# A change to a kernel

A Trainium2 kernel in Tile for eight cores. Each change is traced through the code before it is run; then its result is given, and at the end why.

## The inputs

From the reference program:

~~~python
D_MODEL = 2048
BATCH = 1
SEQ = 512
DEPTH = 1
PLE_DIM = 256
MIX_WIDTH = D_MODEL
LRU_WIDTH = MIX_WIDTH // 2
LRU_BLOCKS = 16
LRU_BLOCK_DIM = LRU_WIDTH // LRU_BLOCKS
CONV_WIDTH = 4
LRU_C = 8.0
HEAD_DIM = 64
N_HEADS = (MIX_WIDTH - LRU_WIDTH) // HEAD_DIM
N_KV = 4
HEADS_PER_KV = N_HEADS // N_KV
KV_W = N_KV * HEAD_DIM
CMP_LEN = 32
CMP_STRIDE = 16
CMP_HIDDEN = 256
SEL_BLOCK = 64
N_SELECT = 16
N_LOCAL_FORCED = 2
WINDOW = 512
Q_BLOCK = 128
SEL_Q_CHUNK = 32
N_BUCKETS = 32
MAX_DISTANCE = 128
D_FF = 4 * D_MODEL
NORM_EPS = 1e-6
NEG_INF = -1e30
FORCE_SCORE = 1e4
IN_SIZES = (LRU_WIDTH, LRU_WIDTH, N_HEADS * HEAD_DIM, KV_W, KV_W, KV_W, KV_W, KV_W, KV_W, 3 * N_HEADS)
IN_DIM = sum(IN_SIZES)
SPLIT_POINTS = tuple(int(v) for v in np.cumsum(IN_SIZES)[:-1])
kernel_name = "hymba_rglru_nsa_hybrid_layer"
~~~

The reference program's inputs, by name, type and shape, before any split over the cores:

~~~text
x: bfloat16 [1, 512, 2048]
p: bfloat16 [1, 1, 512, 256]
norm_mix_pre: bfloat16 [1, 2048]
norm_mix_post: bfloat16 [1, 2048]
norm_mlp_pre: bfloat16 [1, 2048]
norm_mlp_post: bfloat16 [1, 2048]
w_in: bfloat16 [1, 2048, 4656]
conv_w: bfloat16 [1, 4, 1024]
conv_b: bfloat16 [1, 1024]
lru_wa: bfloat16 [1, 16, 64, 64]
lru_ba: bfloat16 [1, 16, 64]
lru_wx: bfloat16 [1, 16, 64, 64]
lru_bx: bfloat16 [1, 16, 64]
lru_lambda: bfloat16 [1, 1024]
cmp_pe_k: bfloat16 [1, 32, 64]
cmp_w1_k: bfloat16 [1, 2048, 256]
cmp_w2_k: bfloat16 [1, 256, 64]
cmp_pe_v: bfloat16 [1, 32, 64]
cmp_w1_v: bfloat16 [1, 2048, 256]
cmp_w2_v: bfloat16 [1, 256, 64]
rel_bias: bfloat16 [32, 16]
gnorm_lru: bfloat16 [1, 1024]
gnorm_nsa: bfloat16 [1, 1024]
w_out: bfloat16 [1, 2048, 2048]
mlp_w1: bfloat16 [1, 2048, 8192]
mlp_w2: bfloat16 [1, 8192, 2048]
ple_gate: bfloat16 [1, 2048, 2048]
ple_proj: bfloat16 [1, 256, 2048]
~~~

## The kernel

This version passes the check below.

~~~python
import math
import numpy as np
import ml_dtypes
import concourse.bass as bass
import concourse.tile as tile
from concourse.libnrt import PhysicalAddress, get_dma_mask_from_physical, logical_to_physical_core_id
from concourse import mybir
BF = mybir.dt.bfloat16
I32 = mybir.dt.int32
ET = mybir.EngineType
F32 = mybir.dt.float32
ALU = mybir.AluOpType
AF = mybir.ActivationFunctionType
AX = mybir.AxisListType
S = 512
D = 2048
KT = 16
NB = 32
EPS = 1e-6
NEG = -1e30
GC = 0.7978845608028654
RADIX = 16
NREV = 992
def input_shard_spec():
    c8 = ("core_a", "core_b", "hbm")
    return {
        "norm_mix_post": (None, c8),
        "norm_mlp_pre": (None, c8),
        "norm_mlp_post": (None, c8),
        "conv_w": (None, None, c8),
        "conv_b": (None, c8),
        "lru_wa": (None, c8, None, None),
        "lru_ba": (None, c8, None),
        "lru_wx": (None, c8, None, None),
        "lru_bx": (None, c8, None),
        "lru_lambda": (None, c8),
        "rel_bias": (None, c8),
        "gnorm_lru": (None, c8),
        "gnorm_nsa": (None, c8),
        "w_out": (None, None, c8),
        "mlp_w1": (None, None, c8),
        "mlp_w2": (None, None, c8),
        "ple_gate": (None, None, c8),
        "ple_proj": (None, None, c8),
    }
def _bucket(n):
    if n < 16:
        return n
    v = 16 + int(math.log(n / 16.0) / math.log(8.0) * 16)
    return min(v, 31)
def _onehot_col(dist):
    col = np.zeros(33, np.float32)
    if dist < 0:
        col[32] = 1.0
        return col
    b = _bucket(dist)
    col[b] += 1.0
    col[31] -= 1.0
    return col
def _consts():
    a = np.zeros((33, 383), np.float32)
    for j in range(383):
        a[:, j] = _onehot_col(480 - (225 + j))
    b = np.zeros((33, NREV), np.float32)
    for i in range(NREV):
        res, quo = i % 16, i // 16
        b[:, res * 62 + quo] = _onehot_col(480 - i)
    oh = np.concatenate([a, b], 1).astype(ml_dtypes.bfloat16)
    m = np.zeros((128, 3, 128), np.float32)
    for i in range(128):
        m[i, 0, i] = 1.0
        m[i, 1, 127 - i] = 1.0
        m[i, 2, (i + 64) % 128] = 1.0
    f = np.zeros((128, 2), np.float32)
    f[:, 0] = (np.arange(128) >= 31)
    return oh, m.reshape(128, 384).astype(ml_dtypes.bfloat16), f
def kernel(tc, ins, outs):
    nc = tc.nc
    V, A, G, T_, SP = nc.vector, nc.scalar, nc.gpsimd, nc.tensor, nc.sync
    out = outs[0][0]
    pid = SP.partition_id()
    grp = SP.snap(pid // 2)
    par = SP.snap(pid % 2)
    vgrp = V.snap(V.partition_id() // 2)
    oh_np, m_np, f_np = _consts()
    oh_d = nc.inline_tensor(oh_np, name="c_onehot")
    m_d = nc.inline_tensor(m_np, name="c_perms")
    f_d = nc.inline_tensor(f_np, name="c_f32")
    NV = 383 + NREV
    vec_d = nc.dram_tensor("vec_scratch", [2, NV], BF)
    from contextlib import ExitStack
    es = ExitStack()
    with es:
        def pool(name, bufs=1):
            return es.enter_context(tc.sbuf_pool(name=name, bufs=bufs))
        cst = pool("cst")
        R1, R2, R3, R4, R5, R6 = (pool(f"R{i}") for i in range(1, 7))
        wk = pool("wk")
        rot = pool("rot", 2)
        psA = es.enter_context(tc.psum_pool(name="psA", bufs=2))
        psS = es.enter_context(tc.psum_pool(name="psS", bufs=4))
        psO = es.enter_context(tc.psum_pool(name="psO", bufs=2))
        es.enter_context(tc.manual_schedule(engines={ET.PE, ET.Activation, ET.DVE, ET.Pool, ET.SP}))
        def mm(shape, name="mm"):
            return psA.tile(shape, F32, tag="mm", name=name)
        def after(dma, ins):
            tc.add_manual_dep(dma.ins, ins.ins.name,
                              mybir.DependencyInfo(mybir.DependencyClass.Sync, mybir.DependencyReason.DATA),
                              reason="load order")
        xst = [R1.tile([128, 4, 512], BF, offset=4096 * i, name=f"xst{i}") for i in range(4)]
        xT = [R1.tile([128, 4, S], BF, offset=16384 + 4096 * i, name=f"xT{i}") for i in range(4)]
        wu = [R2.tile([128, 8, 128], BF, offset=2048 * i, name=f"wu{i}") for i in range(2)]
        wgz = [R2.tile([128, 8, 128], BF, offset=4096 + 2048 * i, name=f"wgz{i}") for i in range(2)]
        cols = [("a", 256, 128), ("q", 384, 128), ("v", 640, 134)]
        wz = {}
        for nm, o, w in cols:
            wz[nm] = R2.tile([128, KT, w], BF, offset=o * KT * 2, name="wz_" + nm)
        cw1 = R2.tile([128, 32, 256], BF, offset=24832, name="cw1")
        oh = R3.tile([33, NV], BF, offset=0, name="oh")
        vrow = R3.tile([2, NV], BF, offset=2752, name="vrow")
        pst = cst.tile([128, 4, 256], BF, name="pst")
        wout = R6.tile([128, KT, 256], BF, offset=0, name="wout")
        wproj = cst.tile([128, 2, 256], BF, name="wproj")
        yl = R5.tile([128, 8, S], BF, offset=0, name="yl")
        yn = [R5.tile([128, 8, 256], BF, offset=8192 + 4096 * i, name=f"yn{i}") for i in range(2)]
        perm = cst.tile([128, 3, 128], BF, name="perm")
        ident, jrev, pswap = perm[:, 0, :], perm[:, 1, :], perm[:, 2, :]
        cf = cst.tile([128, 2], F32, name="cf")
        ones_f = cst.tile([128, 128], BF, name="ones_f")
        ones_b = cst.tile([128, 1], BF, name="ones_b")
        vst = cst.tile([32, 128], BF, name="vst")
        tab = cst.tile([33, 2], BF, name="tab")
        wab = cst.tile([128, 2, 128], BF, name="wab")
        qz = wk.tile([128, 4, S], BF, name="qz")
        vst0 = cst.tile([16, 128], BF, name="vst0")
        vst1 = cst.tile([3, 128], BF, name="vst1")
        hn = cst.tile([128, 4], F32, name="hn")
        vtok = wk.tile([128, 2, 4, 65], BF, name="vtok")
        V.memset(vtok[:], 1.0)
        vcs = wk.tile([32, 65], BF, name="vcs")
        V.memset(vcs[:], 1.0)
        V.memset(tab[32:33, :], NEG)
        V.memset(vst[:], 0.0)
        V.memset(wab[:], 0.0)
        V.memset(ones_f[:], 1.0)
        V.memset(ones_b[:], 1.0)
        up = wk.tile([128, S + 3], F32, name="up")
        V.memset(up[:, 0:3], 0.0)
        kcT = wk.tile([128, 31], BF, name="kcT")
        V.memset(kcT[:], 0.0)
        sel = cst.tile([128, 2, 32], BF, name="sel")
        kS = wk.tile([128, S], BF, name="kS")
        kW = wk.tile([128, S], BF, name="kW")
        xv = ins["x"][0].rearrange("(t p) c -> p t c", p=128)
        win = ins["w_in"][0].rearrange("(k p) c -> p k c", p=128)
        inflight = []
        def ld(out_, in_, us, dep=None):
            d = SP.dma_start(out=out_, in_=in_)
            tot = 0.0
            for prev, u in reversed(inflight):
                if tot >= 2.5:
                    after(d, prev)
                    break
                tot += u
            inflight.append((d, us))
            if dep is not None:
                after(d, dep)
            return d
        def ldw(nm, dst0, col, w):
            ld(wz[nm][:, :, dst0:dst0 + w], win[:, :, bass.ds(col, w)], 2.9 if w == 128 else 1.4)
        wabst = cst.tile([128, 2, 64], BF, name="wabst")
        pest = cst.tile([32, 128], BF, name="pest")
        SP.dma_start(out=perm[:].rearrange("p a b -> p (a b)"), in_=m_d[:, :])
        SP.dma_start(out=vst0[:, :], in_=ins["norm_mix_pre"][0].rearrange("(a b) -> a b", b=128))
        SP.dma_start(out=xst[0][:], in_=xv[:, :, 0:512])
        SP.dma_start(out=vst[0:4, :], in_=ins["conv_w"][0])
        SP.dma_start(out=wu[0][:], in_=win[:, 0:8, bass.ds(pid * 128, 128)])
        SP.dma_start(out=xst[1][:], in_=xv[:, :, 512:1024])
        SP.dma_start(out=tab[0:32, :], in_=ins["rel_bias"][:, :])
        ld(xst[2][:], xv[:, :, 1024:1536], 1.6)
        ld(wgz[0][:], win[:, 0:8, bass.ds(pid * 128 + 1024, 128)], 1.4)
        ld(xst[3][:], xv[:, :, 1536:2048], 1.6)
        ld(oh[:], oh_d[:, :], 0.3)
        ld(wu[1][:], win[:, 8:16, bass.ds(pid * 128, 128)], 1.4)
        ld(wgz[1][:], win[:, 8:16, bass.ds(pid * 128 + 1024, 128)], 1.4)
        G.dma_start(out=vst[4:5, :], in_=ins["conv_b"][:, :])
        G.dma_start(out=vst[7:8, :], in_=ins["lru_lambda"][:, :])
        G.dma_start(out=vst[5:6, :], in_=ins["lru_ba"][0].rearrange("(o a) b -> o (a b)", o=1))
        G.dma_start(out=vst[6:7, :], in_=ins["lru_bx"][0].rearrange("(o a) b -> o (a b)", o=1))
        for j, nm in enumerate(("lru_wa", "lru_wx")):
            G.dma_start(out=wabst[:, j, :], in_=ins[nm][0].rearrange("b i j -> (b i) j"))
        G.dma_start(out=vst[8:9, :], in_=ins["gnorm_lru"][:, :])
        G.dma_start(out=pest[:, 0:64], in_=ins["cmp_pe_v"][0])
        G.dma_start(out=pest[:, 64:128], in_=ins["cmp_pe_k"][0])
        G.dma_start(out=vst1[0:1, :], in_=ins["gnorm_nsa"][:, :])
        G.dma_start(out=vst1[1:3, :], in_=ins["norm_mlp_pre"][0].rearrange("(a b) -> a b", b=128))
        G.dma_start(out=cf[:], in_=f_d[:, :])
        G.memset(qz[:], 0.0)
        G.memset(kS[64:128], 0.0)
        G.memset(kW[0:64], 0.0)
        for k_, r in ((kS, 64), (kS, 96), (kW, 0), (kW, 32)):
            G.memset(k_[r:r + 1], 1.0)
        G.memset(hn[:], -0.5)
        c16 = cst.tile([128, 1], F32, name="c16")
        G.memset(c16[:], 0.0625)
        G.tensor_copy(sel[:], ident[:, 0:2].unsqueeze(2).to_broadcast([128, 2, 32]))
        ldw("a", 0, grp * 64 + 3584 - par * 256, 64)
        ldw("a", 64, grp * 64 + 3072 + par * 1024, 64)
        ldw("q", 0, pid * 128 + 2048, 128)
        ldw("v", 0, grp * 64 + 3840, 64)
        ldw("v", 64, grp * 64 + 4352, 64)
        ldw("v", 128, pid * 6 + 4608, 6)
        for m in range(2):
            for j, nm in enumerate(("cmp_w1_v", "cmp_w1_k")):
                ld(cw1[j * 64:(j + 1) * 64, m * 16:(m + 1) * 16, :],
                   ins[nm][0].rearrange("(l d) h -> d l h", d=64)[:, m * 16:(m + 1) * 16], 1.6)
        cw2 = cst.tile([128, 2, 2, 64], BF, name="cw2")
        ld(cw2[:, 0], ins["cmp_w2_k"][0].rearrange("(m p) d -> p m d", p=128), 0.2)
        ld(cw2[:, 1], ins["cmp_w2_v"][0].rearrange("(m p) d -> p m d", p=128), 0.2)
        base = vec_d[:, :]
        def dram_ap(off, dims):
            return bass.AP(tensor=base.tensor, offset=off, ap=dims)
        bz = cst.tile([128, 2, 256], BF, name="bz")
        bc = cst.tile([128, 2, 56], BF, name="bc")
        gpre = cst.tile([128, 16], F32, name="gpre")
        pt = psS.tile([128, 8, 128], BF, tag="s", name="tpv")
        T_.transpose(pt[:, 0, 0:16], vst0[:, :], ident[0:16, 0:16])
        V.tensor_copy(gpre[:], pt[:, 0, 0:16])
        def bias_rows():
            o = 0
            while o < NV:
                n = min(512, NV - o)
                pv = psS.tile([128, S], F32, tag="s", name="pv")
                T_.matmul(pv[0:2, 0:n], tab[:], oh[:, o:o + n], start=True, stop=True)
                A.copy(vrow[:, o:o + n], pv[0:2, 0:n])
                o += n
        ssx = cst.tile([128, 16], F32, name="ssx")
        def u_mm(c, ps, w):
            for kk in range(4):
                k = c * 4 + kk
                T_.matmul(ps[:], w[k // 8][:, k % 8, :], xT[c][:, kk, :], start=(k == 0), stop=(k == KT - 1))
        vec = cst.tile([128, 16], F32, name="vec")
        peT = cst.tile([128, 32], BF, name="peT")
        cvw, cvb = vec[:, 0:4], vec[:, 4:5]
        gl, gn, gmlp = vec[:, 8:9], vec[:, 9:10], vec[:, 10:12]
        lv = cst.tile([128, 8], F32, name="lv")
        bah, bxh, c1h, c1 = lv[:, 0:1], lv[:, 1:2], lv[:, 2:3], lv[:, 3:4]
        def small_vectors():
            pt = psS.tile([128, 8, 128], BF, tag="s", name="tpv2")
            T_.transpose(pt[:, 0, 0:32], vst[:, :], ident[0:32, 0:32])
            V.tensor_copy(vec[:, 0:9], pt[:, 0, 0:9])
            V.tensor_scalar(out=lv[:, 4:5], in0=vec[:, 7:8], scalar1=-1.0, scalar2=None, op0=ALU.mult)
            V.tensor_scalar(out=lv[:, 0:2], in0=vec[:, 5:7], scalar1=0.5, scalar2=None, op0=ALU.mult)
            V.tensor_tensor(out=lv[:, 5:6], in0=lv[:, 4:5], in1=vec[:, 7:8], op=ALU.min)
            for j in range(2):
                for b in range(2):
                    V.tensor_copy(wab[b * 64:(b + 1) * 64, j, b * 64:(b + 1) * 64], wabst[b * 64:(b + 1) * 64, j, :])
        def rstd(dst, src, n, nm):
            sh = list(src.shape)
            v = rot.tile(sh, F32, tag="nv", name=nm + "_v")
            V.tensor_scalar(out=v[:], in0=src, scalar1=1.0 / n, scalar2=EPS, op0=ALU.mult, op1=ALU.add)
            G.tensor_tensor(out=dst, in0=v[:], in1=hn[:, 0:sh[1]], op=ALU.pow)
        def x_stats(c):
            for t in range(4):
                junk = rot.tile([128, 512], BF, tag="junk2", name="junk")
                acc = ssx[:, t * 4 + c:t * 4 + c + 1]
                if t == 3 and c < 3:
                    V.scalar_tensor_tensor(out=junk[:], in0=xst[c][:, t, :], scalar=1.0, in1=xst[c][:, t, :],
                                           op0=ALU.mult, op1=ALU.mult, accum_out=acc)
                else:
                    A.activation(junk[:], xst[c][:, t, :], AF.Square, accum_out=acc)
        def x_trans(c):
            for kk in range(4):
                k = c * 4 + kk
                pt = psS.tile([128, 8, 128], BF, tag="s", name="tpx")
                for t in range(4):
                    T_.transpose(pt[:, t, :], xst[c][:, t, kk * 128:(kk + 1) * 128], ident)
                V.tensor_scalar(out=xT[c][:, kk, :], in0=pt[:, 0:4].rearrange("p a b -> p (a b)"),
                                scalar1=gpre[:, k:k + 1], scalar2=None, op0=ALU.mult)
        s4 = cst.tile([128, 4], F32, name="s4")
        rx = cst.tile([128, 4], F32, name="rx")
        dg = wk.tile([128, 2, 4, 128], BF, name="dg")
        rxp = wk.tile([128, 4], BF, name="rxp")
        rxd = wk.tile([128, 2, 4], F32, name="rxd")
        Rx = cst.tile([128, S], F32, name="Rx")
        wflat = vtok[:].rearrange("p a b c -> p (a b c)")
        pg = mm([128, S], "pg")
        for _ in range(5):
            T_.matmul(pg[:], wflat[:, 0:128], wflat[:, 0:S], start=True, stop=True)
        x_trans(0); x_stats(0)
        pu = mm([128, S], "pu")
        u_mm(0, pu, wu)
        for _ in range(2):
            T_.matmul(pg[:], wflat[:, 0:128], wflat[:, 0:S], start=True, stop=True)
        x_trans(1); x_stats(1)
        u_mm(1, pu, wu)
        x_trans(2); x_stats(2)
        u_mm(0, pg, wgz)
        x_trans(3); x_stats(3)
        V.reduce_sum(s4[:], ssx[:].rearrange("p (t c) -> p t c", t=4), axis=AX.X)
        rstd(rx[:], s4[:], D, "rx")
        u_mm(1, pg, wgz)
        small_vectors()
        A.activation(lv[:, 6:7], lv[:, 5:6], AF.Exp)
        A.activation(lv[:, 7:8], lv[:, 6:7], AF.Ln, bias=1.0)
        bias_rows()
        G.dma_start(out=vec_d[:, :], in_=vrow[:])
        V.tensor_copy(rxp[:], rx[:])
        V.tensor_copy(rxd[:, 0], rxp[:])
        V.tensor_tensor(out=rxd[:, 1], in0=rx[:], in1=rxd[:, 0], op=ALU.subtract)
        for t in range(4):
            for r in range(2):
                V.tensor_scalar(out=dg[:, r, t, :], in0=ident, scalar1=rxd[:, r, t:t + 1], scalar2=None, op0=ALU.mult)
        u_mm(2, pu, wu); u_mm(2, pg, wgz)
        pr = psS.tile([128, S], F32, tag="s", name="pr")
        for r in range(2):
            T_.matmul(pr[:], ones_f[:], dg[:, r].rearrange("p a b -> p (a b)"), start=(r == 0), stop=(r == 1))
        A.copy(Rx[:], pr[:])
        u_mm(3, pu, wu); u_mm(3, pg, wgz)
        def zmm(nm, name, spare=False, ps=None, ks=range(KT)):
            if ps is None:
                ps = psS.tile([128, S], F32, tag="s", name=name) if spare else mm([128, S], name)
            for k in ks:
                T_.matmul(ps[:], wz[nm][:, k, :], xT[k // 4][:, k % 4, :], start=(k == 0), stop=(k == KT - 1))
            return ps
        groups = [list(range(8))]
        def gather(cc, sem, dst, src, pat):
            inc = cc.remote_dma_broadcast_einops(dst, src, remote_sem=sem, repeat=pat)
            cc.wait_inc(sem, inc, acquire=[dst])
        P3 = "R p f -> S p R f"
        V.tensor_tensor(out=up[:, 3:], in0=pu[:], in1=Rx[:], op=ALU.mult)
        za = zmm("a", "za", True)
        xc = R1.tile([128, S], F32, offset=2048, name="xc")
        V.tensor_scalar(out=xc[:], in0=up[:, 3:], scalar1=cvw[:, 3:4], scalar2=cvb, op0=ALU.mult, op1=ALU.add)
        V.scalar_tensor_tensor(out=lv[:, 5:6], in0=lv[:, 4:5], scalar=0.0, in1=lv[:, 7:8], op0=ALU.max, op1=ALU.add)
        for j in range(3):
            V.scalar_tensor_tensor(out=xc[:], in0=up[:, j:j + S], scalar=cvw[:, j:j + 1], in1=xc[:],
                                   op0=ALU.mult, op1=ALU.add)
        xcb = wk.tile([128, S], BF, name="xcb")
        V.tensor_copy(xcb[:], xc[:])
        pq = zmm("q", "pq", ks=range(6))
        p_r = psS.tile([128, S], F32, tag="s", name="p_r")
        T_.matmul(p_r[:], wab[:, 0, :], xcb[:], start=True, stop=True)
        p_i = psS.tile([128, S], F32, tag="s", name="p_i")
        T_.matmul(p_i[:], wab[:, 1, :], xcb[:], start=True, stop=True)
        gz = R1.tile([128, S], F32, offset=4096, name="gz")
        V.tensor_tensor(out=gz[:], in0=pg[:], in1=Rx[:], op=ALU.mult)
        V.tensor_scalar(out=lv[:, 2:3], in0=lv[:, 5:6], scalar1=-4.0, scalar2=None, op0=ALU.mult)
        V.tensor_scalar(out=lv[:, 3:4], in0=lv[:, 5:6], scalar1=-8.0, scalar2=None, op0=ALU.mult)
        zab = wk.tile([128, S], BF, name="zab")
        V.tensor_tensor(out=zab[:], in0=za[:], in1=Rx[:], op=ALU.mult)
        zs = R4.tile([128, 8, S], BF, offset=0, name="zs")
        with tc.collective(replica_groups=groups, sems=1, shared_outs=[zs[:]], stream="kv") as ca:
            gather(ca, ca.sems[0], zs[:], zab[:], P3)
        G.dma_start(out=bz[:], in_=dram_ap(0, [[1, 128], [NV, 2], [1, 256]]))
        for a in range(8):
            G.dma_start(out=bc[a * 16:(a + 1) * 16, :, 0:55], in_=dram_ap(383 + a, [[62, 16], [NV, 2], [1, 55]]))
        tr = R1.tile([128, S], F32, offset=6144, name="tr")
        A.activation(tr[:], p_r[:], AF.Tanh, scale=0.5, bias=bah)
        ti = R1.tile([128, S], F32, offset=8192, name="ti")
        A.activation(ti[:], p_i[:], AF.Tanh, scale=0.5, bias=bxh)
        g2 = R1.tile([128, S], F32, offset=10240, name="g2")
        A.activation(g2[:], gz[:], AF.Square)
        la = R1.tile([128, S], F32, offset=12288, name="la")
        A.activation(la[:], tr[:], AF.Exp, scale=c1h, bias=c1h)
        A.activation(tr[:], tr[:], AF.Exp, scale=c1, bias=c1)
        pt = psS.tile([128, 8, 128], BF, tag="s", name="tpv3")
        T_.transpose(pt[:, 0, 0:32], pest[:, :], ident[0:32, 0:32])
        T_.transpose(pt[:, 1, 0:3], vst1[:, :], ident[0:3, 0:3])
        zmm("q", "pq", ps=pq, ks=range(6, KT))
        V.tensor_copy(peT[:], pt[:, 0, 0:32])
        V.tensor_copy(vec[:, 9:12], pt[:, 1, 0:3])
        V.tensor_scalar(out=g2[:], in0=g2[:], scalar1=0.044715, scalar2=1.0, op0=ALU.mult, op1=ALU.add)
        V.scalar_tensor_tensor(out=ti[:], in0=ti[:], scalar=1.0, in1=xc[:], op0=ALU.add, op1=ALU.mult)
        V.tensor_tensor(out=g2[:], in0=g2[:], in1=gz[:], op=ALU.mult)
        A.activation(g2[:], g2[:], AF.Tanh, scale=GC)
        V.tensor_scalar(out=tr[:], in0=tr[:], scalar1=1.0 - 2.0 ** -24, scalar2=-1.0, op0=ALU.min, op1=ALU.mult)
        A.activation(tr[:], tr[:], AF.Sqrt, scale=0.0625, bias=c16[:])
        qsb = wk.tile([128, S], BF, name="qsb")
        V.scalar_tensor_tensor(out=qsb[:], in0=pq[:], scalar=0.125, in1=Rx[:], op0=ALU.mult, op1=ALU.mult)
        sg = wk.tile([128, 4, 6], F32, name="sg")
        rxh = wk.tile([128, 4], F32, name="rxh")
        V.tensor_scalar(out=rxh[:], in0=rx[:], scalar1=0.5, scalar2=None, op0=ALU.mult)
        pvs = {}
        def v_mm(t):
            pv = mm([128, S], "pvt") if t < 2 else psS.tile([128, S], F32, tag="s", name="pvt")
            pvs[t] = pv
            for k in range(KT):
                T_.matmul(pv[:, 0:134], xT[k // 4][:, k % 4, t * 128:(t + 1) * 128], wz["v"][:, k, :],
                          start=(k == 0), stop=(k == KT - 1))
        def v_ev(t):
            pv = pvs[t]
            V.tensor_scalar(out=vtok[:, :, t, 0:64], in0=pv[:, 0:128].rearrange("p (a d) -> p a d", a=2),
                            scalar1=rx[:, t:t + 1], scalar2=None, op0=ALU.mult)
            V.tensor_scalar(out=sg[:, t, :], in0=pv[:, 128:134], scalar1=rxh[:, t:t + 1], scalar2=None, op0=ALU.mult)
        v_mm(0)
        pqs = psS.tile([128, S], F32, tag="s", name="pqs")
        T_.matmul(pqs[:], pswap, qsb[:], start=True, stop=True)
        v_mm(1)
        A.copy(qz[0:64, 2, :], qsb[0:64, :])
        A.copy(qz[64:128, 1, :], qsb[64:128, :])
        A.copy(qz[0:64, 3, :], pqs[0:64, :])
        A.copy(qz[64:128, 0, :], pqs[64:128, :])
        G.tensor_tensor(out=ti[:], in0=ti[:], in1=tr[:], op=ALU.mult)
        v_ev(0)
        V.scalar_tensor_tensor(out=gz[:], in0=g2[:], scalar=1.0, in1=gz[:], op0=ALU.add, op1=ALU.mult)
        tcb = wk.tile([128, S], BF, name="tcb")
        lo, hi = slice(0, 64), slice(64, 128)
        def pick(dst, ps_, odd):
            V.tensor_copy(dst[ps_, :], zs[ps_, bass.ds(vgrp * 2 + odd, 1), :].rearrange("p r t -> p (r t)"))
        pick(tcb, lo, 1); pick(tcb, hi, 0)
        blk = wk.tile([128, 32, 31], BF, name="blk")
        tview = bass.AP(tensor=tcb[:].tensor, offset=tcb[:].offset, ap=[list(tcb[:].ap[0]), [1, 32], [16, 31]])
        V.tensor_tensor(out=blk[:], in0=tview, in1=peT[:].unsqueeze(2).to_broadcast([128, 32, 31]), op=ALU.add)
        v_ev(1)
        v_mm(2); v_mm(3)
        pick(kS, lo, 0); pick(kW, hi, 1)
        v_ev(2)
        v_ev(3)
        A.activation(sg[:], sg[:], AF.Tanh)
        ylo = wk.tile([128, S], BF, name="ylo")
        hg = [R4.tile([128, 8, 2, 256], BF, offset=8192 * i, name=f"hg{i}") for i in range(2)]
        cc1 = es.enter_context(ExitStack())
        ssl = cst.tile([128, 8, 4], F32, name="ssl")
        ssn = [cst.tile([128, 8, 2], F32, name=f"ssn{i}") for i in range(2)]
        sso = [cst.tile([128, 8, 2], F32, name=f"sso{i}") for i in range(2)]
        ssh = [cst.tile([128, 8, 2], F32, name=f"ssh{i}") for i in range(2)]
        cc = cc1.enter_context(tc.collective(
            replica_groups=groups, sems=10,
            shared_outs=[t[:] for t in [yl, ssl, *yn, *ssn, *sso, *hg]]))
        semi = iter(cc.sems)
        ylg = wk.tile([128, S], BF, name="ylg")
        nmx = [R1.tile([128, 128], BF, offset=29696 + 256 * t, name=f"nmx{t}") for t in range(4)]
        mTc = [R1.tile([128, 256], BF, offset=30720 + 512 * i, name=f"mTc{i}") for i in range(2)]
        for m_ in (*nmx, *mTc):
            G.memset(m_[:], 0.0)
        V.tensor_tensor_scan(tr[:], la[:], ti[:], 0.0, ALU.mult, ALU.add)
        G.tensor_tensor(out=ylo[:], in0=tr[:], in1=gz[:], op=ALU.mult)
        G.tensor_tensor(out=ylg[:], in0=ylo[:], in1=gl.to_broadcast([128, S]), op=ALU.mult)
        gather(cc, next(semi), yl[:], ylg[:], P3)
        ysq = wk.tile([128, S], BF, name="ysq")
        wo_v = ins["w_out"][0].rearrange("(k p) c -> p k c", p=128)
        ld(pst[:], ins["p"][0, 0].rearrange("(t p) c -> p t c", p=128), 0.8)
        ld(wproj[:], ins["ple_proj"][0].rearrange("(k p) c -> p k c", p=128), 0.4)
        ld(wout[:, 0:8], wo_v[:, 0:8], 1.6)
        ld(wout[:, 8:16], wo_v[:, 8:16], 1.6)
        xo = cst.tile([128, 4, 256], BF, name="xo")
        ld(xo[:], xv[:, :, bass.ds(pid * 256, 256)], 0.8)
        gp = cst.tile([128, 2, 256], BF, name="gp")
        for j, nm in enumerate(("norm_mix_post", "norm_mlp_post")):
            ld(gp[:, j], ins[nm][0:1, :].to_broadcast([128, 256]), 0.2)
        w1v = ins["mlp_w1"][0].rearrange("(k p) c -> p k c", p=128)
        w1c = [R3.tile([128, KT, 256], BF, offset=8192 * i, name=f"w1c{i}") for i in range(4)]
        def ld_w1(i, dep=None):
            for hh in range(2):
                ld(w1c[i][:, 8 * hh:8 * hh + 8], w1v[:, 8 * hh:8 * hh + 8, i * 256:(i + 1) * 256], 1.6, dep)
        ld_w1(0)
        ld_w1(1)
        def ld_w2(lo, hi, dep):
            for i in range(lo, hi):
                if i < 8:
                    ld(w2[i][:], w2v[:, 8 * i:8 * i + 8], 1.6, dep)
                else:
                    ld(wg[:, 8 * (i - 8):8 * (i - 7)], wgv[:, 8 * (i - 8):8 * (i - 7)], 1.6, dep)
        w2 = [R2.tile([128, 8, 256], BF, offset=4096 * i, name=f"w2_{i}") for i in range(8)]
        wg = R2.tile([128, KT, 256], BF, offset=32768, name="wg")
        w2v = ins["mlp_w2"][0].rearrange("(k p) c -> p k c", p=128)
        wgv = ins["ple_gate"][0].rearrange("(k p) c -> p k c", p=128)
        hcb = wk.tile([128, 2, 2, 31], BF, name="hcb")
        phk = mm([128, 2, 31], "phk")
        phv = mm([128, 2, 31], "phv")
        def cmp_hidden():
            for m in range(2):
                for l in range(32):
                    T_.matmul(phk[:, m, :], cw1[64:128, l, m * 128:(m + 1) * 128], blk[64:128, l, :],
                              start=(l == 0), stop=(l == 31))
                    T_.matmul(phv[:, m, :], cw1[0:64, l, m * 128:(m + 1) * 128], blk[0:64, l, :],
                              start=(l == 0), stop=(l == 31))
        h1 = wk.tile([128, 2, 2, 31], F32, name="h1")
        h2_ = wk.tile([128, 2, 2, 31], F32, name="h2c")
        def cmp_act():
            V.tensor_copy(h1[:, 0], phk[:])
            V.tensor_copy(h1[:, 1], phv[:])
            V.tensor_tensor(out=h2_[:], in0=h1[:], in1=h1[:], op=ALU.mult)
            V.tensor_scalar(out=h2_[:], in0=h2_[:], scalar1=0.044715, scalar2=1.0, op0=ALU.mult, op1=ALU.add)
            V.tensor_tensor(out=h2_[:], in0=h2_[:], in1=h1[:], op=ALU.mult)
            A.activation(h2_[:], h2_[:], AF.Tanh, scale=GC)
        def cmp_fin():
            pkc = mm([128, 2, 64], "pkc")
            for m in range(2):
                T_.matmul(pkc[0:64, 0, 0:31], cw2[:, 0, m, :], hcb[:, 0, m, :], start=(m == 0), stop=(m == 1))
            for m in range(2):
                T_.matmul(pkc[0:31, 1, :], hcb[:, 1, m, :], cw2[:, 1, m, :], start=(m == 0), stop=(m == 1))
            V.tensor_scalar(out=kcT[0:64, :], in0=pkc[0:64, 0, 0:31], scalar1=0.5, scalar2=None, op0=ALU.mult)
            V.tensor_scalar(out=vcs[0:31, 0:64], in0=pkc[0:31, 1, :], scalar1=0.5, scalar2=None, op0=ALU.mult)
        cmp_hidden()
        def lru_sq():
            psq = psS.tile([128, S], F32, tag="s", name="psq")
            for t in range(4):
                T_.matmul(psq[:, t:t + 1], ysq[:, t * 128:(t + 1) * 128], ones_b[:], start=True, stop=True)
            sslo = cst.tile([128, 4], F32, name="sslo")
            V.tensor_copy(sslo[:], psq[:, 0:4])
            gather(cc, next(semi), ssl[:], sslo[:], P3)
        pTa = [[R1.tile([128, 384], BF, offset=16384 + 768 * j, name=f"pTa0_{j}") for j in range(4)],
               [R1.tile([128, 896], BF, offset=20480 + 1792 * j, name=f"pTa1_{j}") for j in range(4)]]
        pTc = [R1.tile([32, 2, 256], BF, offset=27648 + 1024 * i, name=f"pTc{i}") for i in range(2)]
        nmc = [cst.tile([128, 4], BF, name=f"nmc{i}") for i in range(2)]
        po = {}
        PJ = (1, 3, 0, 2)
        def qs(j, lo, hi):
            return qz[:, PJ.index(j), lo * 128:hi * 128]
        def keys(j):
            return (kS, kW)[j % 2]
        def scores(t, gs=None, later=None):
            n = (t + 1) * 128
            per = (4, 2, 1, 1)[t]
            for g0 in (range(0, 4, per) if gs is None else gs):
                ps = psS.tile([128, per, 512 // per], F32, tag="s", name="ps")
                for g in range(per):
                    j = PJ[g0 + g]
                    T_.matmul(ps[:, g, 0:n], qs(j, t, t + 1), keys(j)[:, 0:n], start=True, stop=False)
                    w = min(n, 256)
                    T_.matmul(ps[:, g, n - w:n], jrev, bz[:, j // 2, 256 - w:256], start=False, stop=True)
                def red(g0=g0, ps=ps):
                    V.tensor_reduce(nmx[t][:].rearrange("p (g c) -> p g c", c=32)[:, g0:g0 + per, 0], ps[:, :, 0:n], axis=AX.X, op=ALU.max, negate=True)
                if later is None:
                    red()
                else:
                    later.append(red)
        def max_rows(half):
            pt = psS.tile([128, 8, 128], BF, tag="s", name="tpm")
            for i in range(2):
                T_.transpose(pt[:, i, :], nmx[half * 2 + i][:], ident)
            for p in (2, 0, 3, 1):
                r = slice(32 * p, 32 * p + 1)
                V.tensor_copy(qz[r, p, half * 256:half * 256 + 256], pt[r, 0:2, :].rearrange("p a b -> p (a b)"))
        def probs(half, j):
            h = j // 2
            dst = pTa[half][j]
            lo = half * 2
            for b0 in range(0, lo + 2, 2):
                ps = psS.tile([128, S], F32, tag="s", name="pst")
                o = 0
                for b in (b0, b0 + 1):
                    f = max(b, lo)
                    w = (lo + 2 - f) * 128
                    bq = [q for q in range(f, lo + 2) if q - b in (0, 1)]
                    T_.matmul(ps[:, o:o + w], keys(j)[:, b * 128:(b + 1) * 128], qs(j, f, lo + 2), start=True, stop=not bq)
                    for q in bq:
                        d = 128 if q == b else 0
                        T_.matmul(ps[:, o + (q - f) * 128:o + (q - f) * 128 + 128], bz[:, h, d:d + 128], jrev,
                                  start=False, stop=(q == bq[-1]))
                    o += w
                A.activation(dst[:, b0 * 256:b0 * 256 + o], ps[:, 0:o], AF.Exp)
        def pv(half, j):
            h, a = j // 2, j % 2
            for i in range(2):
                t = half * 2 + i
                if t not in po:
                    po[t] = psO.tile([128, 6, 65], F32, tag="o", name="po")
                for b in range(t + 1):
                    if b <= half * 2:
                        c0 = b * 256 + i * 128
                    else:
                        c0 = b * 256
                    T_.matmul(po[t][:, h * 3 + 1 + a, :], pTa[half][j][:, c0:c0 + 128], vtok[:, a, b, :],
                              start=(b == 0), stop=(b == t))
        def cmp_scores(half, later=None):
            ps = psS.tile([128, 4, 128], F32, tag="s", name="psc")
            for i in range(2):
                t = half * 2 + i
                for h in range(2):
                    o = ps[:, 2 * i + h, 0:31]
                    T_.matmul(o, qs(2 * h, t, t + 1), kcT[:], start=True, stop=False)
                    T_.matmul(o, jrev, bc[:, h, 8 * (3 - t):8 * (3 - t) + 31], start=False, stop=True)
            def red():
                V.tensor_reduce(nmc[half][:], ps[:, :, 0:31], axis=AX.X, op=ALU.max, negate=True)
            if later is None:
                red()
            else:
                later.append(red)
        def cmp_rows(half):
            pt = psS.tile([128, 8, 128], BF, tag="s", name="tpmc")
            for i in range(2):
                T_.transpose(pt[0:2, i, :], nmc[half][:, 2 * i:2 * i + 2], ident)
            V.tensor_copy(mTc[half][0:2], pt[0:2, 0:2, :].rearrange("p a b -> p (a b)"))
        def cmp_probs(half):
            lo = half * 2
            ps = psS.tile([128, 2, 256], F32, tag="s", name="pstc")
            for h in range(2):
                T_.matmul(ps[0:31, h, :], kcT[:], qs(2 * h, lo, lo + 2), start=True, stop=False)
                for i in range(2):
                    c0 = 8 * (3 - lo - i)
                    T_.matmul(ps[0:31, h, i * 128:(i + 1) * 128], bc[:, h, c0:c0 + 31], jrev, start=False, stop=False)
                T_.matmul(ps[0:31, h, :], sel[:, h, 0:31], mTc[half][:], start=False, stop=True)
            A.activation(pTc[half][0:31], ps[0:31], AF.Exp)
        def cmp_pv(half):
            for i in range(2):
                t = half * 2 + i
                for h in range(2):
                    T_.matmul(po[t][:, h * 3, :], pTc[half][0:31, h, i * 128:(i + 1) * 128], vcs[0:31, :], start=True, stop=True)
        pT = R1.tile([128, 2, S], BF, offset=14336, name="pT")
        ppj = cst.tile([128, 4, 256], BF, name="ppj")
        def p_proj():
            for k in range(2):
                pt = psA.tile([128, 8, 128], BF, tag="mm", name="tpp")
                for t in range(4):
                    T_.transpose(pt[:, t, :], pst[:, t, k * 128:(k + 1) * 128], ident)
                A.copy(pT[:, k, :], pt[:, 0:4].rearrange("p a b -> p (a b)"))
            yield
            for t in range(4):
                pp = psS.tile([128, 256], F32, tag="s", name="pp")
                for k in range(2):
                    T_.matmul(pp[:], pT[:, k, t * 128:(t + 1) * 128], wproj[:, k, :], start=(k == 0), stop=(k == 1))
                A.activation(ppj[:, t, :], pp[:], AF.Copy, scale=0.5)
                yield
        ssno = [cst.tile([128, 2], F32, name=f"ssno{i}") for i in range(2)]
        ssoo = [cst.tile([128, 2], F32, name=f"ssoo{i}") for i in range(2)]
        ssho = [cst.tile([128, 2], F32, name=f"ssho{i}") for i in range(2)]
        ynT = [cst.tile([128, 256], BF, name=f"ynT{i}") for i in range(2)]
        ytbs, yts = {}, {}
        last = {}
        def norm(half):
            ts = (half * 2, half * 2 + 1)
            cf6 = rot.tile([128, 2, 6], F32, tag="cf6", name="cf6")
            yt = R1.tile([128, 2, 128], F32, offset=2048 + 1024 * half, name="yt")
            yw = R1.tile([128, 2, 6, 64], F32, offset=4096 + 3072 * half, name="yw")
            ytb = rot.tile([128, 2, 128], BF, tag="ytb", name="ytb")
            ytbs[half] = ytb
            yts[half] = yt
            for i, t in enumerate(ts):
                V.reciprocal(cf6[:, i, :], po[t][:, :, 64])
            V.tensor_tensor(out=cf6[:], in0=cf6[:], in1=sg[:, ts[0]:ts[0] + 2, :], op=ALU.mult)
            for i, t in enumerate(ts):
                V.tensor_tensor(out=yw[:, i], in0=po[t][:, :, 0:64], in1=cf6[:, i].unsqueeze(2).to_broadcast([128, 6, 64]), op=ALU.mult)
            w3 = yw[:].rearrange("p i (h a) d -> p (i h) a d", a=3)
            yv = yt[:].rearrange("p i (h d) -> p (i h) d", h=2)
            V.tensor_tensor(out=yv, in0=w3[:, :, 0], in1=w3[:, :, 1], op=ALU.add)
            V.tensor_tensor(out=ytb[:].rearrange("p i (h d) -> p (i h) d", h=2), in0=yv, in1=w3[:, :, 2], op=ALU.add)
        def send_yn(half):
            ptn = psS.tile([128, 8, 128], BF, tag="s", name="tpn")
            for i in range(2):
                T_.transpose(ptn[:, i, :], ytbs[half][:, i], ident)
            last["yn", half] = V.tensor_scalar(out=ynT[half][:], in0=ptn[:, 0:2].rearrange("p a b -> p (a b)"), scalar1=gn, scalar2=None, op0=ALU.mult)
            gather(cc, next(semi), yn[half][:], ynT[half][:], P3)
            for i in range(2):
                A.activation(yts[half][:, i], ytbs[half][:, i], AF.Square, accum_out=ssno[half][:, i:i + 1])
            gather(cc, next(semi), ssn[half][:], ssno[half][:], P3)
        rl = cst.tile([128, 4], F32, name="rl")
        sl4 = cst.tile([128, 4], F32, name="sl4")
        hres = cst.tile([128, 4, 256], F32, name="hres")
        def outproj(half):
            o = rot.tile([128, 2, 256], F32, tag="o", name="o")
            pls = []
            for i in range(2):
                t = half * 2 + i
                pl = mm([128, 2, 256], "pl")
                pls.append(pl)
                for k in range(8):
                    T_.matmul(pl[:, 0, :], yl[:, k, t * 128:(t + 1) * 128], wout[:, k, :], start=(k == 0), stop=(k == 7))
            yield
            for i in range(2):
                t = half * 2 + i
                A.activation(o[:, i, :], pls[i][:, 0, :], AF.Copy, scale=rl[:, t:t + 1])
            yield
            rn = rot.tile([128, 2], F32, tag="rn", name="rn")
            sn2 = rot.tile([128, 2], F32, tag="sn2", name="sn2")
            V.reduce_sum(sn2[:], ssn[half][:].rearrange("p r t -> p t r"), axis=AX.X)
            rstd(rn[:], sn2[:], 1024, f"rn{half}")
            for i in range(2):
                pn = mm([128, 2, 256], "pn")
                for k in range(8):
                    T_.matmul(pn[:, 0, :], yn[half][:, k, i * 128:(i + 1) * 128], wout[:, 8 + k, :], start=(k == 0), stop=(k == 7))
                V.scalar_tensor_tensor(out=o[:, i, :], in0=pn[:, 0, :], scalar=rn[:, i:i + 1], in1=o[:, i, :], op0=ALU.mult, op1=ALU.add)
                junk = rot.tile([128, 256], BF, tag="junk2", name="junk2")
                A.activation(junk[:], o[:, i, :], AF.Square, accum_out=ssoo[half][:, i:i + 1])
                if i == 0:
                    yield
            gather(cc, next(semi), sso[half][:], ssoo[half][:], P3)
            yield
            so2 = rot.tile([128, 2], F32, tag="so2", name="so2")
            ro = rot.tile([128, 2], F32, tag="ro", name="ro")
            V.reduce_sum(so2[:], sso[half][:].rearrange("p r t -> p t r"), axis=AX.X)
            rstd(ro[:], so2[:], D, f"ro{half}")
            hgT = cst.tile([128, 2, 256], BF, name=f"hgT{half}")
            hbs = []
            for i in range(2):
                t = half * 2 + i
                V.scalar_tensor_tensor(out=o[:, i, :], in0=o[:, i, :], scalar=ro[:, i:i + 1], in1=gp[:, 0, :], op0=ALU.mult, op1=ALU.mult)
            for i in range(2):
                hb = rot.tile([128, 256], BF, tag="hb", name="hb")
                V.tensor_tensor(out=hb[:], in0=o[:, i, :], in1=xo[:, half * 2 + i, :], op=ALU.add)
                hbs.append(hb)
            yield
            pt = psS.tile([128, 2, 2, 128], BF, tag="s", name="tph")
            for i in range(2):
                for m in range(2):
                    T_.transpose(pt[:, m, i, :], hbs[i][:, m * 128:(m + 1) * 128], ident)
            for m in range(2):
                last[half] = V.tensor_scalar(out=hgT[:, m, :], in0=pt[:, m].rearrange("p a b -> p (a b)"), scalar1=gmlp[:, m:m + 1], scalar2=None, op0=ALU.mult)
            gather(cc, next(semi), hg[half][:].rearrange("p r m t -> p r (m t)"), hgT[:].rearrange("p m t -> p (m t)"), P3)
            yield
            for i in range(2):
                t = half * 2 + i
                V.tensor_tensor(out=hres[:, t, :], in0=o[:, i, :], in1=xo[:, t, :], op=ALU.add)
                junk = rot.tile([128, 256], BF, tag="junk2", name="junk2")
                A.activation(junk[:], hres[:, t, :], AF.Square, accum_out=ssho[half][:, i:i + 1])
            yield
        def adv(g, n=1):
            for _ in range(n):
                next(g, None)
        pj = p_proj()
        cmp_act()
        scores(0)
        V.scalar_tensor_tensor(out=hcb[:], in0=h2_[:], scalar=1.0, in1=h1[:], op0=ALU.add, op1=ALU.mult)
        scores(1)
        cmp_fin()
        A.activation(ysq[:], ylo[:], AF.Square)
        red0 = []
        scores(2, (0,), red0)
        max_rows(0)
        adv(pj)
        cmp_scores(0)
        lru_sq()
        probs(0, 0)
        cmp_rows(0)
        probs(0, 1); pv(0, 0)
        V.tensor_scalar(out=sg[:], in0=sg[:], scalar1=0.5, scalar2=0.5, op0=ALU.mult, op1=ALU.add)
        V.tensor_scalar(out=sg[:, 0, :].rearrange("p (r a) -> p r a", r=2)[:, :, 0],
                        in0=sg[:, 0, :].rearrange("p (r a) -> p r a", r=2)[:, :, 0],
                        scalar1=cf[:, 0:1], scalar2=None, op0=ALU.mult)
        red0[0]()
        probs(0, 2); pv(0, 1); cmp_probs(0)
        scores(2, (1,))
        probs(0, 3); pv(0, 2); cmp_pv(0)
        scores(2, (2,))
        pv(0, 3)
        red2 = []
        scores(2, (3,), red2)
        cmp_scores(1, red2)
        scores(3, (0,), red2)
        norm(0)
        op0, op1 = outproj(0), outproj(1)
        adv(op0)
        V.reduce_sum(sl4[:], ssl[:].rearrange("p r t -> p t r"), axis=AX.X)
        rstd(rl[:], sl4[:], 1024, "rl")
        send_yn(0)
        adv(op0)
        ld_w1(2, last["yn", 0])
        for r in red2:
            r()
        scores(3, (1, 2, 3))
        adv(op0)
        max_rows(1); cmp_rows(1)
        adv(op0)
        probs(1, 0)
        probs(1, 1); pv(1, 0)
        adv(op0)
        probs(1, 2); pv(1, 1)
        cmp_probs(1)
        adv(op0)
        probs(1, 3); pv(1, 2); cmp_pv(1); pv(1, 3)
        norm(1)
        adv(op1, 2)
        adv(pj, 1)
        send_yn(1)
        adv(op0)
        ld_w1(3, last["yn", 1])
        ld_w2(0, 3, last["yn", 1])
        hid = [[R1.tile([128, 8, 2, 256], BF, offset=8192 * i, name=f"hid0_{i}") for i in range(4)], []]
        ho = [R5.tile([128, 4, 512], BF, offset=4096 * i, name=f"ho{i}") for i in range(2)]
        phs = {}
        def up_mm(half, mp, ms=(0, 1)):
            if 0 in ms:
                phs[half, mp] = mm([128, 2, 256], "ph")
            ph = phs[half, mp]
            for m in ms:
                for k in range(KT):
                    T_.matmul(ph[:, m, :], w1c[mp][:, k, m * 128:(m + 1) * 128], hg[half][:, k // 2, k % 2, :],
                              start=(k == 0), stop=(k == KT - 1))
        def up_ev(half, mp):
            rl_ = rot.tile([128, 512], BF, tag="relu", name="rl_")
            A.activation(rl_[:], phs[half, mp][:].rearrange("p a b -> p (a b)"), AF.Relu)
            last["up", half, mp] = V.tensor_tensor(out=ho[half][:, mp], in0=rl_[:], in1=rl_[:], op=ALU.mult)
        def mlp_up(half, mp):
            up_mm(half, mp)
            up_ev(half, mp)
        def send_hid(c2, sem, half, mp):
            gather(c2, sem, hid[half][mp][:].rearrange("p r m t -> p r (m t)"), ho[half][:, mp], P3)
        mlp_up(0, 0)
        ld_w2(3, 10, last["up", 0, 0])
        adv(pj, 8)
        adv(op1, 2)
        up_mm(0, 1)
        adv(op1)
        up_ev(0, 1)
        up_mm(0, 2, (0,))
        adv(op1)
        up_mm(0, 2, (1,))
        up_ev(0, 2)
        cc1.close()
        with tc.collective(replica_groups=groups, sems=6, shared_outs=[t[:] for t in [*hid[0], *ssh]], stream="hid0") as c2:
            for mp in range(3):
                send_hid(c2, c2.sems[mp], 0, mp)
            adv(op1)
            mlp_up(0, 3)
            send_hid(c2, c2.sems[3], 0, 3)
            for h in range(2):
                gather(c2, c2.sems[4 + h], ssh[h][:], ssho[h][:], P3)
        for mp in range(4):
            mlp_up(1, mp)
            hid[1].append(R3.tile([128, 8, 2, 256], BF, offset=8192 * mp, name=f"hid1_{mp}"))
        with tc.collective(replica_groups=groups, sems=4, shared_outs=[t[:] for t in hid[1]], stream="hid1") as c2:
            for mp in range(4):
                send_hid(c2, c2.sems[mp], 1, mp)
        h2g = [R4.tile([128, 8, 2, 128], BF, offset=4096 * i, name=f"h2g{i}") for i in range(4)]
        ssf = [cst.tile([128, 8, 1], F32, name=f"ssf{i}") for i in range(4)]
        ssfo = [cst.tile([128, 1], F32, name=f"ssfo{i}") for i in range(4)]
        outr = [(R5 if t < 2 else R6).tile([128, 8, 256], BF, offset=(8192 if t < 2 else 0) + 4096 * (t % 2), name=f"outr{t}")
                for t in range(4)]
        c3 = es.enter_context(tc.collective(replica_groups=groups, sems=12,
                                            shared_outs=[t[:] for t in [*h2g, *ssf, *outr]], stream="post"))
        sem3 = iter(c3.sems)
        h2 = hres
        rh = cst.tile([128, 4], F32, name="rh")
        fs = {}
        def rh_calc(half):
            sh2 = rot.tile([128, 2], F32, tag="sh2", name="sh2")
            V.reduce_sum(sh2[:], ssh[half][:].rearrange("p r t -> p t r"), axis=AX.X)
            V.tensor_scalar(out=sh2[:], in0=sh2[:], scalar1=1.0 / D, scalar2=EPS, op0=ALU.mult, op1=ALU.add)
            V.reciprocal(rh[:, 2 * half:2 * half + 2], sh2[:])
        def down(t):
            half, i = t // 2, t % 2
            pf = mm([128, 256], "pf")
            for n in range(64):
                mp, r, m = n // 16, n // 2 % 8, n % 2
                T_.matmul(pf[:], hid[half][mp][:, r, m, i * 128:(i + 1) * 128], w2[r][:, mp * 2 + m, :], start=(n == 0), stop=(n == 63))
                if n == 31:
                    yield
            f = rot.tile([128, 256], F32, tag="f", name="f")
            fs[t] = f
            A.activation(f[:], pf[:], AF.Copy, scale=rh[:, t:t + 1])
            junk = rot.tile([128, 256], BF, tag="junk2", name="junk2")
            A.activation(junk[:], f[:], AF.Square, accum_out=ssfo[t][:])
            gather(c3, next(sem3), ssf[t][:], ssfo[t][:], P3)
            yield
        hbp, obs, obf = {}, {}, {}
        def post_a(t):
            f = fs[t]
            sf = rot.tile([128, 1], F32, tag="sf", name="sf")
            rf = rot.tile([128, 1], F32, tag="rf", name="rf")
            V.reduce_sum(sf[:], ssf[t][:].rearrange("p r t -> p (r t)"), axis=AX.X)
            rstd(rf[:], sf[:], D, f"rf{t}")
            if t == 3:
                V.tensor_tensor(out=obs[0][:], in0=obs[0][:], in1=ppj[:, 0, :], op=ALU.mult)
            V.scalar_tensor_tensor(out=f[:], in0=f[:], scalar=rf[:], in1=gp[:, 1, :], op0=ALU.mult, op1=ALU.mult)
            hb = rot.tile([128, 256], BF, tag="hb", name="hb2")
            V.tensor_tensor(out=hb[:], in0=f[:], in1=hres[:, t, :], op=ALU.add)
            hbp[t] = hb
        def post_b(t):
            f, hb = fs[t], hbp[t]
            h2T = rot.tile([128, 2, 128], BF, tag="h2T", name="h2T")
            pt = psS.tile([128, 8, 128], BF, tag="s", name="tph2")
            for m in range(2):
                T_.transpose(pt[:, m, :], hb[:, m * 128:(m + 1) * 128], ident)
            V.tensor_copy(h2T[:], pt[:, 0:2, :])
            gather(c3, next(sem3), h2g[t][:].rearrange("p r m t -> p r (m t)"), h2T[:].rearrange("p m t -> p (m t)"), P3)
            if t < 3:
                res(t)
        def res(t):
            V.tensor_tensor(out=h2[:, t, :], in0=fs[t][:], in1=hres[:, t, :], op=ALU.add)
            V.tensor_tensor(out=h2[:, t, :], in0=h2[:, t, :], in1=ppj[:, t, :], op=ALU.add)
        def ple_a(t):
            pgt = psS.tile([128, 256], F32, tag="s", name="pgt")
            for k in range(KT):
                T_.matmul(pgt[:], h2g[t][:, k // 2, k % 2, :], wg[:, k, :], start=(k == 0), stop=(k == KT - 1))
            th = rot.tile([128, 256], F32, tag="th", name="th")
            obs[t] = th
            A.activation(th[:], pgt[:], AF.Tanh, scale=0.5)
        def ple_b(t):
            th = obs[t]
            if t:
                V.tensor_tensor(out=th[:], in0=th[:], in1=ppj[:, t, :], op=ALU.mult)
            ob = cst.tile([128, 256], BF, name=f"ob{t}")
            V.tensor_tensor(out=ob[:], in0=th[:], in1=h2[:, t, :], op=ALU.add)
            A.copy(outr[t][:, 0, :], ob[:])
            obf[t] = ob
        rh_calc(0)
        rh_calc(1)
        d = [down(t) for t in range(4)]
        adv(d[0], 2)
        adv(d[1]); post_a(0); adv(d[1])
        post_b(0)
        adv(d[2]); post_a(1); post_b(1); adv(d[2])
        adv(d[3]); post_a(2); post_b(2)
        adv(d[3])
        ple_a(0)
        ple_a(1)
        post_a(3)
        ple_b(0)
        post_b(3)
        ple_b(1)
        res(3)
        ple_a(2)
        ple_b(2)
        ple_a(3)
        ple_b(3)
        osem = [next(sem3) for _ in range(4)]
        for arm in tc.SwitchCoreId([ET.Pool, ET.SP], n=256):
            chip0 = arm.logical - arm.logical % 8
            def phys(r):
                return PhysicalAddress.from_phys(logical_to_physical_core_id(chip0 + r, arm.node_id_4) % 128,
                                                 node_id=arm.node_id_4)
            dst = phys(0)
            def mask(src):
                return get_dma_mask_from_physical(src.phys, dst.phys)
            rank = arm.logical % 8
            for t in range(4):
                if rank:
                    c3.remote_dma(outr[t][:, rank, :], obf[t][:], remote_sem=osem[t], pid=dst.pnc,
                                  routing_id=dst.rid, dma_engine_mask=mask(arm.pa))
                else:
                    c3.wait_inc(osem[t], sum(bin(mask(phys(r))).count("1") for r in range(1, 8)), acquire=[outr[t][:]])
                    SP.dma_start(out=out[t * 128:(t + 1) * 128, :], in_=outr[t][:].rearrange("p r c -> p (r c)"))
~~~

## The check

Each version is built for the chip and then run in the instruction-level simulator with its race detector on. The run must end, and the outputs must be finite and agree with the reference within bounds. A version can fail by a data race, a semaphore race, a deadlock, NaN or inf, wrong values, a read of memory that it has not written, or a refusal by the build. The simulator fills memory that was never written with NaN and refuses most reads of bytes that still belong to an earlier tile. Tile gives a tile its slot at its first write; tiles of one tag take their slots in the order in which the code first writes them, while other ready work may be reordered; a deadlock over slots is found when the kernel is built. The race detector takes semaphore waits and drains, with what follows from them, as order. Queue order serves between TensorE's matmuls and transposes, except in the row-tile case below; on another engine it does not order a compute instruction's write after an earlier compute instruction's read, whatever the distance. It also counts as data races, when nothing orders them, two engines on one PSUM bank and 32-partition quadrant, reads included; two matmuls from different row tiles of one tiling mode into one bank and quadrant; and two Pool instructions in which different Q7 cores both read or both write the same 16 partitions, the cores being counted from each operand's start partition. A wait on an engine's compute instruction covers its earlier compute instructions. Most reads of SBUF or PSUM bytes last written under another tensor's name are refused, padding included.

## Change 1, to the kernel above

~~~diff
--- before.py
+++ after.py
@@ -818,7 +818,7 @@
         ssfo = [cst.tile([128, 1], F32, name=f"ssfo{i}") for i in range(4)]
         outr = [(R5 if t < 2 else R6).tile([128, 8, 256], BF, offset=(8192 if t < 2 else 0) + 4096 * (t % 2), name=f"outr{t}")
                 for t in range(4)]
-        c3 = es.enter_context(tc.collective(replica_groups=groups, sems=12,
+        c3 = es.enter_context(tc.collective(replica_groups=groups, sems=13,
                                             shared_outs=[t[:] for t in [*h2g, *ssf, *outr]], stream="post"))
         sem3 = iter(c3.sems)
         h2 = hres
@@ -906,6 +906,7 @@
         ple_a(3)
         ple_b(3)
         osem = [next(sem3) for _ in range(4)]
+        sent = next(sem3)
         for arm in tc.SwitchCoreId([ET.Pool, ET.SP], n=256):
             chip0 = arm.logical - arm.logical % 8
             def phys(r):
@@ -918,7 +919,7 @@
             for t in range(4):
                 if rank:
                     c3.remote_dma(outr[t][:, rank, :], obf[t][:], remote_sem=osem[t], pid=dst.pnc,
-                                  routing_id=dst.rid, dma_engine_mask=mask(arm.pa))
+                                  routing_id=dst.rid, dma_engine_mask=mask(arm.pa), local_sem=sent)
                 else:
                     c3.wait_inc(osem[t], sum(bin(mask(phys(r))).count("1") for r in range(1, 8)), acquire=[outr[t][:]])
                     SP.dma_start(out=out[t * 128:(t + 1) * 128, :], in_=outr[t][:].rearrange("p r c -> p (r c)"))
~~~

### Trace

1. The diff, hunk by hunk.
   - Hunk 1: `sems=12` becomes `sems=13` in the `c3` collective, stream "post". No tile, tag or shape changes.
   - Hunk 2: `sent = next(sem3)`, after the four `osem` values.
   - Hunk 3: `local_sem=sent` on `c3.remote_dma(...)`, in the `if rank:` branch only. Operands, `remote_sem`, mask and ids stay.

2. Does the iterator hold enough semaphores? `down(t)` takes one for `ssf[t]`, four in all; `post_b(t)` takes one for `h2g[t]`, four in all; `osem` takes four. That is 12, so the old iterator was empty at this point. `sent` takes number 13 of 13, so there is no StopIteration and no aliasing with a semaphore that any `wait_inc` reads.

3. Does the chip have one more semaphore? The Trainium skill's overview gives 256 per NeuronCore. The collectives ask for 1, 10, 6, 4 and now 13, which is 34 even if none is reused, and 27 belong to the scheduler's logical processors. The sum of 61 leaves room. How many the builder sets aside for collectives is not printed.

4. The arms by hand.
   - Rank 0: t=0 waits on `osem[0]` for the sum of mask bits of ranks 1 to 7, acquires `outr[0]` and stores it; t=3 does the same with `osem[3]`. It never names `sent`.
   - Rank 1: t=0 sends `obf[0]` into `outr[0][:, 1, :]` at core 0, raising core 0's `osem[0]` and this core's `sent`; t=1 and t=2 follow, then t=3 with `osem[3]` and the same `sent`.
   - Rank 7: the same with column block 7.
   So `sent` takes increments from four DMAs on each of seven cores and none on rank 0.

5. Can the remote counts change? The expected value on `osem[t]` is the number of mask bits over seven senders. Neither `remote_sem` nor `dma_engine_mask` is edited, so rank 0's wait should still be met by the same arrivals.

6. Are the bytes still ordered? `obf[t]` is the `cst` tile `ob{t}`, written once by `V.tensor_tensor(out=ob[:], ...)`, and no later line writes it. `outr[t]` block r on rank 0 is written only by rank r, and rank 0 reads after `wait_inc`. `A.copy(outr[t][:, 0, :], ob[:])` writes block 0 locally. If the builder's own tracking of local completion gives way to `sent`, no later write of `obf` is left exposed.

7. May four DMAs in flight share one semaphore? The DMA page of the Trainium skill warns that completions of a later DMA can meet a wait meant for an earlier one. That needs a wait at an intermediate value. A search of the code after `sent = next(sem3)` finds no `wait_inc` on it, so no partial count can release anything early.

8. What follows from no wait at all? `osem` increments land at rank 0 and are consumed there by `wait_inc`. `sent` increments land on ranks 1 to 7 and no printed line consumes them. The next event is the close of `es`, which closes `c3` and gives its 13 semaphores back. If that close clears `sent`, the clear has to be ordered after the last of four transfers. The DMA page puts most of the roughly 2 µs fixed cost in the write receipt, so the t=3 send can still be outstanding when Pool has issued it and the arm has ended.

9. Could something else order that clear? The first candidate is the kernel-tail drain and barrier. Issue on Pool does not wait for the DMA's completion, so a barrier over engines covers the send only if a DMA semaphore is waited for. Without `local_sem`, the builder had to follow local completion itself: `h2T` in `rot` has two slots and is rewritten by `post_b(2)` after the send of `post_b(0)`. With `sent` named by the code, whether that tracking remains is not printed. How `c3` releases its semaphores is also not printed.

10. Weighing. Slots, bytes, remote counts, iterator length and operands close. The one open place is `sent`: seven cores raise it from four DMAs each, and nothing printed waits on it before `c3` closes. The forecast is a semaphore race, an increment unordered with the clear at the end. A pass remains quite possible if the tail still waits for those DMAs; in that case the riskiest access is the last increment of `sent`.

Verdict before the run: it fails with a semaphore race (chance of passing: 43 in 100).

### Result

The version failed with a semaphore race.

~~~text
concourse.bass_interp.WorkerRaceCondition: Worker process crashed during simulation: 2 (exit code 1), 3 (exit code 1), 4 (exit code 1), 5 (exit code 1), 6 (exit code 1), 7 (exit code 1), 8 (exit code 1)
Worker 2 raised bass_rust.SemaphoreRace: Pool (I-7337) clears semaphore 101:collective_0_88 from 112 to 0 but is not ordered after these increments of it, which may then land after it:
Pool (I-2210) (incremented it to 64)
Pool (I-2211) (incremented it to 80)
Pool (I-2212) (incremented it to 96)
Pool (I-2213) (incremented it to 112)
(The other workers' errors are in this exception's `raised`, and on stderr.)
~~~

## Trying a fix

Steps 8 and 10 found it. Worker 2, likely rank 1, sends four times; semaphore 101 rises to 64, 80, 96 and 112, then Pool (I-7337) clears it unordered. No `wait_inc` announces `sent`; announcing 4 * 16 in each sending arm makes the kernel's end wait.

~~~diff
--- before.py
+++ after.py
@@ -924,2 +924,4 @@
                     c3.wait_inc(osem[t], sum(bin(mask(phys(r))).count("1") for r in range(1, 8)), acquire=[outr[t][:]])
                     SP.dma_start(out=out[t * 128:(t + 1) * 128, :], in_=outr[t][:].rearrange("p r c -> p (r c)"))
+            if rank:
+                c3.wait_inc(sent, 4 * 16, acquire_for_writing=[obf[t][:] for t in range(4)])
~~~

The four increments are counted by one announced total, awaited at the kernel's end before the clear; rank 0 announces nothing and the join pads it. No slot or space is added. The main risk is the count: the message shows steps of 16 for worker 2 only, and another rank's mask could give a different local step, which would deadlock. The full DMA completion count of 16 makes a pass likelier. Chance of passing: 76 in 100.

The patched version deadlocked.

~~~text
concourse.bass_interp.DeadlockException: Deadlock detected!
 Core 4 deadlocked waiting for Sem101 (collective_0_88), sem=80 is_ge 112 in instruction I-8951
 Core 4 deadlocked waiting for Sem97 (barrier_Pool_Activation_PE_DVE_SP_release), sem=0 is_ge 1 in instruction I-7584
~~~

### A second try, on top of the first

The first try's patch fell short: its wait on Sem101 now exists, but its count is wrong for some ranks. The wait asks for 112, which is 48 counted before these sends plus 4 * 16. Core 4 stops at 80, so its four sends gave 32, or 8 each, while worker 2's gave 16 each. The barrier wait on Sem97 likely only follows from that stall. The step therefore differs by core, and in the sending call only `dma_engine_mask=mask(arm.pa)` can account for that: likely one increment per engine in the mask, as the sum for `osem[t]` already counts. The fixed 16 in `c3.wait_inc(sent, 4 * 16, ...)` set the deadlock off. A repair has to announce four times the bits of the arm's own mask.

~~~diff
--- before.py
+++ after.py
@@ -925,3 +925,3 @@
                     SP.dma_start(out=out[t * 128:(t + 1) * 128, :], in_=outr[t][:].rearrange("p r c -> p (r c)"))
             if rank:
-                c3.wait_inc(sent, 4 * 16, acquire_for_writing=[obf[t][:] for t in range(4)])
+                c3.wait_inc(sent, 4 * bin(mask(arm.pa)).count("1"), acquire_for_writing=[obf[t][:] for t in range(4)])
~~~

Each sending arm now announces what its four sends raise: 64 where the mask has 16 bits, 32 where it has 8. The join pads smaller arms and rank 0 up to the largest, so the end wait can be met and covers every increment before the clear. The remaining risk is that the local step does not equal the mask's bits on some rank, or that the padding is refused. Both known steps, 16 and 8, fit, so a pass is likely. Chance of passing: 88 in 100.

The patched version passed the check.

The pass confirms that an announced count on `sent`, taken from the arm's own mask, puts the clear after the four sends. It is a cure: the change stays whole, no send waits for another, and no printed line writes `obf` later. It was not run on a chip. The first try's "full DMA completion count of 16" proved false for core 4. The tries guessed at left-out lines for the local step, marked likely.

## Why change 1 failed

At its end a Tile kernel waits for every announced count. Change 1 announced none for `sent`, so nothing ordered its clear after the sends' increments. The announced total must also be exactly what this core's sends raise. The deadlock showed that the local step is not a fixed 16 on all cores; the pass fits one increment per bit of the sender's mask, the same quantity that `osem[t]` already sums over the senders. Totals may differ between arms, since the join pads the smaller ones up to the largest.

The 48 present before the sends is not explained by printed lines; earlier use of the same semaphore is likely. The kernel before the change passed no `local_sem`, so it had no such count; how it followed local completion is not printed.

No printed line waits for data on `sent` after these sends.

The trace in hindsight. Steps 7 and 8 decided it, and both hold: no `wait_inc` names `sent`, and the clear at the end has to be ordered after the last send. Recounts hold: 4 + 4 + 4 = 12 semaphores before `sent`, which is the 13th; 1 + 10 + 6 + 4 + 13 = 34, and 61 with 27; four sends on each of seven cores. The result answers the doubt of steps 9 and 10 whether the tail still waits for them: not for `sent`. Step 2's "no aliasing" holds among the 13 of `c3`; the 48 makes it doubtful across the earlier collectives. Step 5 named the mask bits as the remote count; the deadlock and the patched version's pass point to the same bits for the local count. Step 9's remark on how the builder follows completion without `local_sem` rested on `h2T` and its two slots in `rot`.

To carry over. When a `remote_dma` gains a `local_sem`, check that a `wait_inc` announces its full count on every core that sends, taken from the engine mask that the send is given where it has one and not from a fixed 16, because the semaphore's clear at the end waits only for announced counts.
